# A change to a kernel

A Trainium2 kernel in raw Bass. Each change is traced through the code before it is run; then its result is given, and at the end why.

## The inputs

From the reference program:

~~~python
D_MODEL = 1024
BATCH = 1
SEQ = 1024
DEPTH = 1
EPS = 1e-6
POOL_WINDOWS = (2, 4, 8, 16)
POOL_GROUP = D_MODEL // 8
POOL_WIDTH = len(POOL_WINDOWS) * POOL_GROUP
DIL_PAIRS = ((128, 1), (512, 4), (2048, 16))
DIL_HEADS_PER_GROUP = 4
DIL_HEADS = len(DIL_PAIRS) * DIL_HEADS_PER_GROUP
DIL_HEAD_DIM = 64
DIL_QKV_WIDTH = DIL_HEADS * DIL_HEAD_DIM
DIL_OUT_WIDTH = DIL_HEADS_PER_GROUP * DIL_HEAD_DIM
REL_BUCKETS = 32
REL_MAX_DIST = 2048
SB_HEADS = 4
SB_HEAD_DIM = 128
SB_WIDTH = SB_HEADS * SB_HEAD_DIM
SB_BLOCK = 128
S5_WIDTH = D_MODEL // 2
S5_CH = 16
S5_GROUPS = S5_WIDTH // S5_CH
S5_STATE = 64
FFN_HIDDEN = ((8 * D_MODEL + 3 * 256 - 1) // (3 * 256)) * 256
N_BRANCHES = 4
IN_WIDTH = POOL_WIDTH + 3 * DIL_QKV_WIDTH + 3 * SB_WIDTH + S5_WIDTH
BRANCH_WIDTHS = (POOL_WIDTH, DIL_OUT_WIDTH, SB_WIDTH, S5_WIDTH)
BRANCH_WIDTH = sum(BRANCH_WIDTHS)
DN_HEAD_DIM = 128
DN_WIDTH = D_MODEL // 2
DN_HEADS = DN_WIDTH // DN_HEAD_DIM
SHORT_CONV = 4
GLA_VAL_DIM = 128
def setup_inputs(seed=0):
    out = dict(first_inputs(seed))
    for name, value in second_inputs(seed + 1).items():
        if name != "x":
            out[name + "_2"] = value
    return out
def setup_inputs(seed=0):
    import zlib
    import numpy as np
    out = dict(_drawn_inputs(seed))
    spreads = {}
    factors = {'pool_scale': 3.018,
     's5_a_re': 200.0,
     's5_a_im': 62.72,
     's5_log_dt': 64.0,
     's5_b_re': 64.0,
     's5_b_im': 64.0,
     's5_c_re': 64.0,
     's5_c_im': 64.0,
     'ffn_norm_g': 2.955}
    for name, (base, spread) in spreads.items():
        noise = np.random.default_rng([zlib.crc32(name.encode()), seed]).standard_normal(out[name].shape)
        drawn = base * np.exp(spread * noise) if base else spread * noise
        out[name] = jnp.asarray(drawn.astype(out[name].dtype))
    for name, factor in factors.items():
        out[name] = (out[name] * factor).astype(out[name].dtype)
    return out
~~~

## The kernel

This version passes the check below. Parts that the changes do not touch are left out, as marked.

~~~python
import math
import numpy as np
import concourse.bass as bass
from concourse import mybir
from concourse.alu_op_type import AluOpType as ALU
F32 = mybir.dt.float32
F32R = mybir.dt.float32r
I32 = mybir.dt.int32
ACT = mybir.ActivationFunctionType
AXX = mybir.AxisListType.X
T = 1024
NEG = -1.0e30
EPS = 1e-6
ALPHA = 2.0 ** 0.25
MAGIC = 12582912.0
FFN_CUT = (6, 8, 8)
PLAIN = (2, 3)
DILS = (1, 4, 16)
HN_ = (0, 2, 1, 3)
VCOLS = {}
_at = 0
for _n, _w in (("attn_g", 8), ("ffn_g", 8), ("fin_g", 8), ("ln0_g", 8), ("ln0_b", 8), ("ln1_g", 8), ("ln1_b", 8),
               ("ln2_g", 8), ("ln2_b", 8), ("pool_s", 4), ("s5_d", 4), ("c", 8), ("b_ada", 48), ("conv", 48),
               ("dn_g", 1), ("gla_bg", 2), ("gla_g", 1), ("fconv", 132), ("fconv_b", 44), ("alog", 4), ("dtb", 4),
               ("a_re", 16), ("a_im", 16), ("ldt", 16)):
    VCOLS[_n] = (_at, _w)
    _at += _w
NV = _at
def t5_buckets(dil):
    dist = np.arange(129) * dil
    df = np.maximum(dist, 1).astype(np.float32)
    large = 16 + (np.log(df / np.float32(16)) / np.float32(math.log(2048 / 16)) * np.float32(16)).astype(np.int32)
    large = np.minimum(large, 31)
    return np.where(dist < 16, dist, large)
def shape_constants():
    c = {}
    i = np.arange(128)
    c["ident"] = np.eye(128, dtype=np.float32)
    c["upper"] = (i[:, None] <= i[None, :]).astype(np.float32)
    c["negU"] = -(i[:, None] >= i[None, :]).astype(np.float32)
    c["mS"] = np.where(i[:, None] > i[None, :], 0.0, NEG).astype(np.float32)
    c["mT"] = np.where(i[:, None] <= i[None, :], 0.0, NEG).astype(np.float32)
    lev = np.zeros((7, 128, 128), np.float32)
    for l in range(7):
        s = 1 << l
        lev[l] = ((i[:, None] // s) % 2 == 1) & ((i[None, :] // s) == (i[:, None] // s) - 1)
    c["lev"] = np.concatenate([lev[0]] + [lev[l].T[:, i // (1 << l) % 2 == 1] for l in range(1, 7)], 1)
    c["mG"] = ((i[:, None] <= i[None, :]) & (i[:, None] // 64 == i[None, :] // 64)).astype(np.float32)
    c["scanm"] = np.broadcast_to((np.arange(T) % 64 != 0).astype(np.float32), (128, T))
    c["tpos"] = np.broadcast_to(np.arange(T, dtype=np.float32), (128, T))
    cnt = np.zeros((128, 4, 16), np.float32)
    for g, w in enumerate((2, 4, 8, 16)):
        cnt[:, g, :] = np.float32(1.0) / np.minimum(np.arange(16) + 1, w).astype(np.float32)
    c["cnt"] = cnt.reshape(128, 64)
    hot = np.zeros((32, 3, 384), np.float32)
    pen = np.full((128, 3, 384), NEG, np.float32)
    for g, d in enumerate(DILS):
        b = t5_buckets(d)
        for dist in range(129):
            hot[b[dist], g, dist + 127] = 1.0
            pen[:, g, dist + 127] = 0.0
    c["hot"] = np.concatenate([hot.reshape(32, 1152), np.zeros((96, 1152), np.float32)])
    c["pen"] = pen.reshape(128, 1152)[0:4]
    blk = np.where(i[:, None] // 64 == i[None, :] // 64, 0.0, NEG).astype(np.float32)
    c["blk"] = blk
    return {k: np.ascontiguousarray(v) for k, v in c.items()}
# ... lines 67 to 73 stand in the diff
for _hp in range(2):
    PROJ += [("gq", 16 + _hp), ("gk", 18 + _hp), ("gv", 20 + 2 * _hp), ("gv", 21 + 2 * _hp)]
    _h = 2 * _hp
    PROJ += [("q", _h), ("k", 4 + _h), ("v", 8 + _h)] + [("z", 12 + _h)] * (_hp == 0)
    PROJ += [("gz", 24 + _h), ("gz", 25 + _h)]
    PROJ += [("q", _h + 1), ("k", 5 + _h), ("v", 9 + _h)] + [("z", 12 + _h)] * (_hp == 1) + [("z", 13 + _h)]
def weight_plan():
    plan = []
    def tiles(name, fts, kt, k0=0):
        for ft in fts:
            plan.append((name, ft, k0, kt))
    def merge(b, kt, beside=()):
        for ft in range(9):
            if ft < 8 and (b, ft) not in EARLY:
                plan.append(("w_gate", b * 8 + ft, 0, 8))
            if ft == 1:
                plan.extend(("w_in", x, 0, 8) for x in beside)
            if ft:
                plan.append((f"w_br{b}", ft - 1, 0, kt))
    def ups(name, plain):
        tiles(name, [x for i in range(plain) for x in (i, i + 22)], 8)
        for i in range(plain, 22):
            tiles(name, (i, i + 22), 8)
            plan.extend((name + s, i, 0, 8) for s in ("_s12", "_s34"))
    tiles("w_in", range(34, 38), 8)
    tiles("w_gate", [8 * b + ft for b, ft in EARLY_S5], 8)
    tiles("w_glu", [x for i in range(4) for x in (i, i + 4)], 4)
    merge(3, 4)
    tiles("w_in", range(0, 4), 8)
    merge(0, 4)
    tiles("w_in", [4, 5], 8)
    for g in range(3):
        tiles("w_in", [10 + 2 * g, 11 + 2 * g, 16 + 2 * g, 17 + 2 * g] + ([6 + 2 * g, 7 + 2 * g] if g < 2 else []), 8)
    tiles("w_gate", [8 * b + ft for b, ft in EARLY_DIL], 8)
    merge(1, 2, (22, 26, 30))
    for h in range(1, 4):
        tiles("w_in", [22 + h, 26 + h, 30 + h], 8)
    tiles("w_gate", [8 * b + ft for b, ft in EARLY_SB], 8)
    merge(2, 4)
    tiles("w_out", range(8), 8)
    ups("w_up", PLAIN[0])
    k0 = 0
    for n in FFN_CUT:
        tiles("w_down", range(8), n, k0)
        k0 += n
    tiles("w_down", range(8), n, k0 - n)
    tiles("w_in2", [ft for _, ft in PROJ], 8)
    tiles("w_o", range(8), 8)
    tiles("w_o", range(8), 8)
    ups("w_up2", PLAIN[1])
    k0 = 0
    for n in FFN_CUT:
        tiles("w_down2", range(8), n, k0)
        k0 += n
    return plan
PLAN = weight_plan()
RING = 3
KEPT = len(PLAN) - 5
def place(i):
    return i % RING if i < KEPT else RING + i - KEPT
def is_sums(i):
    return PLAN[i][0].endswith(("_s12", "_s34"))
def last_sums(i):
    for j in range(i + 1, min(i + 4, len(PLAN))):
        if PLAN[j][0].endswith("_s34"):
            return j
def used_part(i):
    if i + 2 < len(PLAN) and PLAN[i + 2][0].endswith("_s34"):
        return slice(4, 8)
# ... lines 143 to 187 left out
class Signals:
    def __init__(self, new):
        self.new, self.sems, self.now, self.value, self.written = new, {}, {}, {}, False
    def count(self, kind, which, by):
        name = SEMAPHORE.get(kind, kind)
        n = self.now[name] = self.now.get(name, 0) + by
# ... lines 194 to 203 left out
    def land(self, kind, *which):
        return self.count(kind, which, 16)
    def at(self, kind, which):
        return SEMAPHORE.get(kind, kind), self.value[kind, which] if self.written else 0
class Counted:
    def then_inc(self, *a):
        return self
# ... lines 211 to 216 left out
    def dma_start(self, *a, **k):
        return self
# ... lines 219 to 242 left out
class Engine:
    def __init__(self, e, signals, own):
        self.e, self.signals, self.own, self.n, self.past, self.products = e, signals, own, 0, {}, 0
    def wait_ge(self, kind, *which):
        if (kind, which) == (self.own, (0,)):
            return
        name, value = self.signals.at(kind, which)
        if value > self.past.get(name, 0):
            self.e.wait_ge(self.signals.sems[name], value)
            self.past[name] = value
# ... lines 253 to 258 left out
    def next_product(self, name, ft, k0=0):
# ... lines 260 to 263 left out
class Pairs:
    def __init__(self, aps):
        self.aps, self.read_by, self.place = aps, {}, {}
    def take(self, pe, ring, name, *until):
        p = ring[0]
        ring.append(ring.pop(0))
        for x in self.read_by.get(p, ()):
# ... lines 271 to 276 left out
def build(nc, A, out, scr, spill, bsc, hid):
    from contextlib import ExitStack
    ctx = ExitStack()
    with ctx:
        sig = Signals(lambda kind: ctx.enter_context(nc.semaphore(kind)))
        give, land = sig.give, sig.land
# ... lines 283 to 341 left out
        def begin_sp(sp, name, ft, k0=0):
# ... lines 343 to 346 left out
        def begin_act(act, name, ft, k0=0):
# ... lines 348 to 351 left out
        def begin_dve(dve, name, ft, k0=0):
# ... lines 353 to 361 left out
        def half_steps(pe, i, ps, xs, hf, order=None, done=True, signal=None):
# ... lines 363 to 681 left out
        for hf in range(2):
# ... lines 683 to 698 left out
        def beside_pe(pe):
            def stream():
                for p, (name, ft) in enumerate(BESIDE):
                    done = ("s5_u", ft - 34) if name == "w_in" else ("gate", ft // 8, ft % 8)
# ... lines 703 to 708 left out
        def beside_act(act, slot):
            for kind, p in slot_events(slot, 6, 2):
# ... lines 711 to 713 left out
                else:
# ... lines 715 to 717 left out
                    else:
# ... lines 719 to 722 left out
                        act.e.activation(g_early, psum.of(BESIDE0 + p), ACT.Sigmoid).then_inc(*give("gate", ft // 8, ft % 8))
# ... lines 724 to 727 left out
        def beside_sp(sp, slot):
            for kind, p in slot_events(slot, 0, 0):
# ... lines 730 to 732 left out
                elif name == "w_gate" and p < len(BESIDE) - 1:
                    sp.wait_ge("gate", ft // 8, ft % 8)
                    sp.e.dma_start(spill[:, 18 + ft, :], g_early).then_inc(*land("gate_out", ft // 8, ft % 8))
# ... lines 736 to 1063 left out
            _, ada = COND[j0]
            for i in range(16):
                yield
                j = j0 + i // 8
                if i % 8 == 7:
                    for _ in range(2 if i < 8 else 5):
                        yield
                    ps = psum.take(pe, [3], f"ada{j}", ("mod", j))
                    pe.wait_ge("ada", j0, i)
                    for f in range(8):
                        ins = pe.e.matmul(ps[:, f:f + 1], ada[i // 8][:, f * 128:(f + 1) * 128], ones[:, 0:1], start=True, stop=True)
                    ins.then_inc(*give("ada_mm", j))
        SG = {3: [sgl[0], sgl[1]], 0: None, 1: None, 2: None}
        BEFORE = {0: 3, 1: 0, 2: 1}
        KT = {3: 4, 0: 4, 1: 2, 2: 4}
        def gate_buffer(b, ft):
            if b == 3:
                return g_early if ft == 0 else SG[3][(ft - 1) % 2]
            return SG[b][ft % 2]
        def merge_pe(pe, b, ys, branch=None, beside=iter(())):
            def gate(ft):
                if (b, ft) not in EARLY:
                    product(pe, dense, "w_gate", b * 8 + ft, XN, ("gate", b, ft))
            if b != 3:
                gate(0)
            for ft in range(8):
                if ft < 7:
                    gate(ft + 1)
                if ft == 0 and branch:
                    branch(pe)
                next(beside, None)
                product(pe, dense, f"w_br{b}", ft, ys, ("merged", 3, ft) if b == 3 else ("br", b, ft))
                next(beside, None)
                next(beside, None)
            for _ in beside:
                pass
        def merge_act(act, b, clear, branch=None, done=None):
            def gate(ft):
                if (b, ft) in EARLY:
                    return
                i = begin_act(act, "w_gate", b * 8 + ft)
                act.wait_ge("prod", i)
                if ft - 2 >= (1 if b == 3 else 0):
                    act.wait_ge("merged", b, ft - 2)
                else:
                    act.wait_ge(*clear)
                act.e.activation(gate_buffer(b, ft), psum.of(i), ACT.Sigmoid).then_inc(*give("gate", b, ft))
            if b != 3:
                gate(0)
            for ft in range(8):
                if ft < 7:
                    gate(ft + 1)
                if ft == 0 and branch:
                    branch(act)
                begin_act(act, f"w_br{b}", ft)
                if done:
                    done(act, ft)
        def merge_dve(dve, b, branch=None, beside=iter(()), done=None):
            def gate(ft):
                if (b, ft) not in EARLY:
                    begin_dve(dve, "w_gate", b * 8 + ft)
            if b != 3:
                gate(0)
            for ft in range(8):
                if ft < 7:
                    gate(ft + 1)
                if ft == 0 and branch:
                    branch(dve)
                next(beside, None)
# ... lines 1133 to 1139 stand in the diff
                    dve.e.tensor_tensor(g, psum.of(i), g, ALU.mult).then_inc(*give("br", b, ft))
                    dve.wait_ge("br", b, ft)
                    dve.wait_ge("merged", BEFORE[b], ft)
                    dve.e.tensor_tensor(merged[:, ft, :], merged[:, ft, :], g, ALU.add).then_inc(*give("merged", b, ft))
                next(beside, None)
                next(beside, None)
                if done:
                    done(dve, ft)
            for _ in beside:
                pass
        def merge_sp(sp, b, clear, branch=None, beside=iter(())):
            def gate(ft):
                if (b, ft) not in EARLY:
                    begin_sp(sp, "w_gate", b * 8 + ft)
                elif (b, ft) not in RESIDENT:
                    if ft - 2 >= (1 if b == 3 else 0):
                        sp.wait_ge("merged", b, ft - 2)
# ... lines 1157 to 1163 stand in the diff
                if ft < 7:
                    gate(ft + 1)
                if ft == 0 and branch:
                    branch(sp)
                next(beside, None)
                begin_sp(sp, f"w_br{b}", ft)
                next(beside, None)
                next(beside, None)
            for _ in beside:
                pass
        def early_pe(pe, ring, gates):
            for b, ft in gates:
                yield from product_steps(pe, ring, "w_gate", 8 * b + ft, XN, ("gate", b, ft))
        def early_act(act, gates, into, clear, tables=None):
            for n, (b, ft) in enumerate(gates):
                i = begin_act(act, "w_gate", 8 * b + ft)
                for _ in range(7):
                    yield
                act.wait_ge("prod", i)
                act.wait_ge("gate_out", *gates[n - 1]) if n else act.wait_ge(*clear)
                act.e.activation(into, psum.of(i), ACT.Sigmoid).then_inc(*give("gate", b, ft))
                if tables:
                    act.e.preload_act_table_set(tables)
                yield
        def early_dve(dve, gates):
            for b, ft in gates:
                begin_dve(dve, "w_gate", 8 * b + ft)
                for _ in range(8):
                    yield
        def early_sp(sp, gates, into):
            for b, ft in gates:
                begin_sp(sp, "w_gate", 8 * b + ft)
                for _ in range(8):
                    yield
                if (b, ft) not in RESIDENT:
                    sp.wait_ge("gate", b, ft)
                    sp.e.dma_start(spill[:, 18 + 8 * b + ft, :], into).then_inc(*land("gate_out", b, ft))
        PADW = 16
        cnt = mem("cnt", work_at, [128, 64])
        pw = mem("pw", work_at + 256, [128, 4, 128])
        psets = [[mem("pool", work_at + 2304 + (3 * a + b) * 4160, [128, PADW + T]) for b in range(3)] for a in range(2)]
        pool_top = work_at + 2304 + 6 * 4160
        SG[0] = [tile("sg", pool_top + n * TB) for n in range(2)]
        YPOOL = [(Y[0][:, f, :], Y[1][:, f, :], ("yp_lo", f)) for f in range(4)]
        def window_tiles(g):
            u, s, s2 = psets[g % 2]
            src, dst = u, s
            for _ in range(g + 1):
                src, dst = dst, (s2 if dst is s else s)
            return u, s, s2, src, dst
        def pool_sp(sp):
            sp.wait_ge("merged", 3, 7)
            sp.wait_ge("mod", 1)
            sp.e.dma_start(cnt, A["c_cnt"]).then_inc(*land("c_cnt"))
            sp.e.dma_start(pw, A["pool_w"]).then_inc(*land("c_pw"))
            for g in range(4):
                begin_sp(sp, "w_in", g)
        def pool_pe(pe):
            for g in range(5):
                if g < 4:
                    product(pe, dense, "w_in", g, XN, ("pool_u", g))
                if 1 <= g < 4:
                    pool_mix_pe(pe, g - 1)
        def pool_mix_pe(pe, g):
            dst = window_tiles(g)[4]
            ps = psum.take(pe, dense, f"pmix{g}", ("pool_y", g))
            pe.wait_ge("c_pw")
            pe.wait_ge("pool_m", g, 2)
            for h in range(2):
                ins = pe.e.matmul(ps[:, h * 512:(h + 1) * 512], pw[:, g, :], dst[:, PADW + h * 512:PADW + (h + 1) * 512], start=True, stop=True)
# ... lines 1234 to 1643 left out
        def sb_sp(sp):
# ... lines 1645 to 1650 left out
            drive([early_sp(sp, EARLY_SB, sbv)])
        def sb_pe(pe):
# ... lines 1653 to 1688 left out
            for p in range(2, 8):
                bank.read_by[p] = [x for x in psum.read_by.get(p // 2, ())]
# ... lines 1691 to 1695 left out
            for h in range(4):
                side = qkv(h + 1) if h < 3 else early_pe(pe, ring, EARLY_SB)
# ... lines 1698 to 1717 left out
        def sb_act(act):
# ... lines 1719 to 1771 left out
            for h in range(4):
                side = qkv(h + 1) if h < 3 else early_act(act, EARLY_SB, sbv, ("sb_vT", 3), "natural_log_exp_and_others")
# ... lines 1774 to 1805 left out
        def sb_dve(dve):
# ... lines 1807 to 1859 left out
            for h in range(4):
                side = qkv(h + 1) if h < 3 else early_dve(dve, EARLY_SB)
# ... lines 1862 to 1975 left out
        def as_banks():
            for p in range(3):
                bank.read_by[2 * p] = bank.read_by[2 * p + 1] = psum.read_by.get(p, ())
        def as_pairs():
            for p in range(4):
                psum.read_by[p] = bank.read_by.get(2 * p, ()) + bank.read_by.get(2 * p + 1, ())
# ... lines 1982 to 2202 left out
        def ffn1_pe(pe):
# ... lines 2204 to 2219 left out
            for ft in range(8):
                down_half(pe, 1, ft, 1, hs, ft == TOTAL and (lambda: ln0_total_pe(pe)))
# ... lines 2222 to 2263 left out
                            ln0_first_act(act, k)
                        act.wait_ge("f1_x", LAST, k, hf)
                        if ft == 0:
                            act.wait_ge("f1_h", 21)
                        if k >= 2:
                            act.wait_ge("t1_add", k - 1, hf)
                        act.e.activation((tail_tmp if k else tail_sq)[:, half[hf]], X2[:, k, half[hf]], ACT.Square).then_inc(*give("t1_sq", k, hf))
        def tail_pool(pool):
            for hf in range(2):
                t = tail_sq[:, half[hf]]
                for k in range(1, 8):
                    pool.wait_ge("t1_sq", k, hf)
                    pool.wait_ge("t1_add", k - 1, hf) if k > 1 else pool.wait_ge("t1_sq", 0, hf)
                    pool.e.tensor_tensor(t, t, tail_tmp[:, half[hf]], ALU.add).then_inc(*give("t1_add", k, hf))
        def ffn1_dve(dve, before_root):
            def times(i):
                u = FUV[i % 2]
                dve.wait_ge("f1_val", i)
                dve.wait_ge("f1_silu", i)
                dve.e.tensor_tensor(u, u, FSG[i % 2], ALU.mult).then_inc(*give("f1_h", i))
            for i in range(PLAIN[0]):
                j = begin_dve(dve, "w_up", i)
                if i == 0:
                    before_root()
                    dve.wait_ge("f1_root")
                dve.wait_ge("prod", j)
                dve.e.tensor_tensor(FSG[i % 2], psum.of(j), rstd1, ALU.mult).then_inc(*give("f1_gate", i))
                j = begin_dve(dve, "w_up", 22 + i)
                if i == 0:
                    for x in (3, 2):
                        sum_lo(dve, 1, x)
                dve.wait_ge("prod", j)
                dve.e.tensor_tensor(FUV[i % 2], psum.of(j), rstd1, ALU.mult).then_inc(*give("f1_val", i))
                if i == 0:
                    sum_lo(dve, 1, 4)
                if i < PLAIN[0] - 1:
                    times(i)
                    hidden_lo(dve, 1, i, FUV[i % 2])
            for i in range(PLAIN[0], 22):
                begin_dve(dve, "w_up", i)
                s, u = FSG[i % 2], FUV[i % 2]
                if i == PLAIN[0]:
                    sum_lo(dve, 1, 1)
                    times(i - 1)
                else:
                    finish(i - 1, dve, times)
                begin_dve(dve, "w_up", 22 + i)
                c11_dve(dve, 1, i, s[:, half[0]])
                hidden_lo(dve, 1, i - 1, FUV[(i - 1) % 2])
                begin_dve(dve, "w_up_s12", i)
                u2_dve(dve, 1, i)
                begin_dve(dve, "w_up_s34", i)
                results_dve(dve, 1, i, s[:, half[1]], u[:, half[0]])
                dve.wait_ge("sv_c12", 1, i)
                dve.e.tensor_tensor(s, s, rstd1, ALU.mult).then_inc(*give("f1_gate", i))
            for c, k0, n in PARTS[:LAST]:
                for ft in range(8):
                    j = begin_dve(dve, "w_down", ft, k0)
                    if c == 0 and ft == 0:
                        finish(21, dve, times)
                        hidden_lo(dve, 1, 21, FUV[1])
                    dve.wait_ge("prod", j)
                    dve.wait_ge("f1_x", c - 1, ft) if c else dve.wait_ge(f"away{ft}", "in", 1)
                    dve.e.tensor_tensor(X2[:, ft, :], psum.of(j), X2[:, ft, :], ALU.add).then_inc(*give("f1_x", c, ft))
            comb_dve(dve)
            c, k0, n = PARTS[LAST]
            for hf in range(2):
                x, t = X2[:, :, half[hf]], tail_sum[hf]
                for ft in range(8):
# ... lines 2333 to 2338 stand in the diff
                    dve.wait_ge("prod", j)
                    dve.wait_ge("f1_x", LAST - 1, ft)
                    dve.e.tensor_tensor(x[:, ft, :], psum.of(j)[:, half[hf]], x[:, ft, :], ALU.add).then_inc(*give("f1_x", LAST, ft, hf))
                    dve.wait_ge("f1_x", LAST, ft, hf)
                    if ft == 0:
                        dve.e.tensor_scalar(t, x[:, 0, :], vec("fin_g", 0), None, ALU.mult).then_inc(*give("t1_sum", 0, hf))
# ... lines 2345 to 2350 stand in the diff
            dve.e.tensor_tensor(u, u, rstd1, ALU.mult).then_inc(*give("f1_val", i))
            times(i)
        def ffn2_pe(pe):
            first = [opened(pe, dense, "w_up2", ft, ("f2_raw", v, i)) for ft, v, i in ((0, 0, 0), (22, 1, 0), (1, 0, 1))]
            norm = ln1_second_pe(pe)
            for i, ps in first:
                for _ in half_steps(pe, i, ps, HX2, 0, done=False):
                    next(norm, None)
            for _ in norm:
                pass
            drive([half_steps(pe, i, ps, HX2, 1) for i, ps in first[:2]])
            drive([half_steps(pe, i, ps, HX2, 1) for i, ps in first[2:]])
            for i in range(1, PLAIN[1]):
                if i > 1:
                    product(pe, dense, "w_up2", i, WHOLE2, ("f2_raw", 0, i))
                product(pe, dense, "w_up2", 22 + i, WHOLE2, ("f2_raw", 1, i))
            as_banks()
            for i in range(PLAIN[1], 22):
                seven_pe(pe, 2, i)
            as_pairs()
            for c in range(LAST):
                down_pe(pe, 2, c)
            hs = hidden_of(2, LAST)
            for ft in range(8):
                down_half(pe, 2, ft, 0, hs)
            for ft in range(8):
                down_half(pe, 2, ft, 1, hs, ft == TOTAL and (lambda: ln_total_pe(pe, "ln2")))
                ln_first_pe(pe, "ln2", ft, GUV[0], ("t2_sum", 7))
                if ft == SHIFT:
                    ln_sum_pe(pe, "ln2", 1, GUV[0], ("t2_sum", SHIFT - 1))
        def down_half(pe, f, ft, hf, hs, inside=None):
            c, k0, n = PARTS[LAST]
            again = ("again", ft) if (f, hf) == (2, 1) else None
            if again:
                i = len(PLAN) - 8 + ft
                ps = psum.take(pe, dense, again, ("f2_x", LAST, ft, hf))
            else:
                i, ps = opened(pe, dense, DOWN[f], ft, (f"f{f}_x", LAST, ft, hf), k0=k0)
            steps = half_steps(pe, i, ps, [(hi, lo, (ready, ready)) for hi, lo, ready in hs], hf, signal=again)
            if inside:
                next(steps)
                next(steps)
                inside()
            drive([steps])
        def tap(act, v, i):
            ft = 22 * v + i
            if i:
                act.wait_ge("f2_h", i - 1)
            act.e.activation(GCB[v], GSG[v][:, FPAD:], ACT.Identity, scale=vec("fconv", 88 + ft), bias=vec("fconv_b", ft)).then_inc(*give("f2_tap", v, i))
        def ffn2_act(act):
            _, _, ga, ba = COMB[1]
            def silu(i):
                act.wait_ge("f2_conv", 0, i)
                act.e.activation(GCB[0], GCB[0], ACT.Silu).then_inc(*give("f2_silu", i))
            plain = [(i, v) for i in range(PLAIN[1]) for v in range(2)]
            j = begin_act(act, "w_up2", 0)
            ln1_second_act(act)
            for n, (i, v) in enumerate(plain):
                act.wait_ge("prod", j)
                raw = psum.of(j)
                if n + 1 < len(plain):
                    j = begin_act(act, "w_up2", plain[n + 1][0] + 22 * plain[n + 1][1])
                else:
                    begin_act(act, "w_up2", PLAIN[1])
                    sum_hi(act, 2, 1)
                    p1_act(act, 2, PLAIN[1])
                act.wait_ge("f2_conv", v, i - 1) if i else act.wait_ge("f2_zero", v)
                act.e.copy(GSG[v][:, FPAD:], raw).then_inc(*give("f2_raw", v, i))
                act.wait_ge("f2_raw", v, i)
# ... lines 2420 to 2444 left out
            for c, k0, n in PARTS:
                for ft in range(16 if c == LAST else 8):
# ... lines 2447 to 2458 left out
                    if ft >= 8:
                        ln_first_act(act, "ln2", ft - 8, lrstd[2], X1)
                        for k in SHIFTED.get(ft - 8, ()):
# ... lines 2462 to 2602 left out
        SCALED = {4: (0, 1, 2), 5: (3, 4, 5), 6: (6, 7)}
# ... lines 2604 to 2621 left out
        TOTAL = 4
# ... lines 2623 to 2625 left out
        def ln_first_act(act, ln, slot, rstd, X):
# ... lines 2627 to 2629 left out
            elif slot == TOTAL:
                ln_root_act(act, ln, 0, rstd)
            for k in SCALED.get(slot - 1, ()):
                ln_last_act(act, ln, k, 0, X)
        def ln_first_dve(dve, ln, slot, mu, rstd, X, *ready):
            if slot == 1:
                ln_mu_dve(dve, ln, 0, mu)
            for k in ADDED.get(slot, ()):
# ... lines 2638 to 2641 left out
            for k in SCALED.get(slot, ()):
                ln_scale_dve(dve, ln, k, 0, rstd, X)
            if ln == "ln1":
                for k in SCALED.get(slot - 2, ()):
# ... lines 2646 to 2672 left out
            inverse_root(act, L0[hf][6], bank.of(f"rfin{hf}"), T, ("rfin", hf), tables=False)
        def ln0_square_act(act, k, hf):
            act.wait_ge("ln0_c", k, hf)
            if hf and k >= 4:
                act.wait_ge("ln0_ss", k - 4, hf)
            act.e.activation(L0[1][k % 4] if hf else ln0_squares[k], X2[:, k, half[hf]], ACT.Square).then_inc(*give("ln0_sq", k, hf))
        def ln0_root_act(act, hf):
            act.e.preload_act_table_set("natural_log_exp_and_others")
            act.wait_ge("ln0_w", hf)
            inverse_root(act, L0[hf][5], L0[hf][5], T, ("ln0_root", hf), tables=False)
        def ln0_last_act(act, k, hf):
            gs, bs = COMB[0][0:2]
            t = L0[hf][k % 4]
            act.wait_ge("cmb", 0)
            if k >= 4:
                act.wait_ge("ln0_lo", k - 4, hf)
            act.wait_ge("ln0_x", k, hf)
            act.e.activation(t, X2[:, k, half[hf]], ACT.Identity, scale=gs[:, k:k + 1], bias=bs[:, k:k + 1]).then_inc(*give("ln0_m", k, hf))
            act.wait_ge("ln0_m", k, hf)
            hi_of(act, XH[0][:, k, half[hf]], t, "ln0_hi", k, hf)
        def ln0_mu_dve(dve, hf):
            dve.wait_ge("ln0_s", hf)
            dve.e.tensor_scalar(L0[hf][4], bank.of(f"ln0_s{hf}"), 1.0 / T, None, ALU.mult).then_inc(*give("ln0_mu", hf))
            dve.wait_ge("ln0_mu", hf)
        def ln0_centre_dve(dve, k, hf):
            dve.wait_ge("f1_x", LAST, k, hf)
            x = X2[:, k, half[hf]]
            dve.e.scalar_tensor_tensor(x, x, vec("fin_g", k), L0[hf][4], ALU.mult, ALU.subtract).then_inc(*give("ln0_c", k, hf))
        def ln0_var_dve(dve, hf):
            m, w, rf = L0[hf][4:7]
            dve.wait_ge("rfin", hf)
            dve.wait_ge("ln0_c", 7, hf)
            dve.e.tensor_tensor(m, rf, rf, ALU.mult).then_inc(*dve.step())
            dve.wait_ge(*dve.last)
            dve.wait_ge("ln0_ss", 7, hf)
            dve.e.tensor_tensor(w, bank.of(f"ln0_ss{hf}"), m, ALU.mult).then_inc(*give("ln0_w", hf))
        def ln0_factor_dve(dve, hf):
            w, rf = L0[hf][5:7]
            dve.wait_ge("ln0_root", hf)
            dve.e.tensor_tensor(w, w, rf, ALU.mult).then_inc(*dve.step())
            dve.wait_ge(*dve.last)
        def ln0_scale_dve(dve, k, hf):
            x = X2[:, k, half[hf]]
            dve.wait_ge("ln0_sq", k, hf)
            dve.e.tensor_tensor(x, x, L0[hf][5], ALU.mult).then_inc(*give("ln0_x", k, hf))
        def ln0_lo_dve(dve, k, hf):
            dve.wait_ge("ln0_hi", k, hf)
            lo_of(dve, XH[1][:, k, half[hf]], L0[hf][k % 4], XH[0][:, k, half[hf]], "ln0_lo", k, hf)
        def ln0_first_pe(pe, slot):
            if slot == 0:
                ln0_sum_pe(pe, 0)
            elif slot == 1:
                ln0_rfin_pe(pe, 0)
        def ln0_first_act(act, slot):
            if slot in (1, 2):
                for k in range(4 * slot - 4, 4 * slot):
                    ln0_square_act(act, k, 0)
                if slot == 2:
                    ln0_rfin_act(act, 0)
            elif slot == TOTAL:
                ln0_root_act(act, 0)
            for k in SCALED.get(slot - 1, ()):
                ln0_last_act(act, k, 0)
        def ln0_first_dve(dve, slot):
            if slot == 1:
                ln0_mu_dve(dve, 0)
            for k in ADDED[2] if slot == 2 else ():
                ln0_add_dve(dve, k)
            if slot in (1, 2):
# ... lines 2742 to 2753 stand in the diff
            ln0_sum_pe(pe, 1)
            for _ in range(5):
                yield
            for k in range(8):
                ln0_square_pe(pe, k, 1)
                if k == 1:
                    ln0_rfin_pe(pe, 1)
                if k % 2:
                    yield
        def ln0_second_act(act):
            for k in range(8):
                ln0_square_act(act, k, 1)
                if k == 3:
                    ln0_rfin_act(act, 1)
            ln0_root_act(act, 1)
# ... lines 2769 to 2776 stand in the diff
            ln0_var_dve(dve, 1)
            ln0_factor_dve(dve, 1)
            for k in range(9):
                if k < 8:
                    ln0_scale_dve(dve, k, 1)
                if k:
                    ln0_lo_dve(dve, k - 1, 1)
        m_addr = heap
        upper = mem("upper", y_at + 2 * TB, [128, 128])
        mS = mem("mS", y_at + 8704, [128, 128])
        mT = mem("mT", y_at + 9216, [128, 128])
        lev = mem("lev", y_at + 9728, [128, 512])
        abt = mem("abt", y_at + 13312, [128, 8, 8])
        beta, la, t1_, gl, G, nG, eG, kl = (mem("g", y_at + 13568 + 128 * n, [128, 8, 4]) for n in range(8))
        na = mem("na", y_at + 14592, [128, 4])
        fl = lambda z: z.rearrange("p a b -> p (a b)")
        ft_at = y_at + 14656
        FT = [[tile("FT", ft_at + (2 * h + n) * TB) for n in range(2)] for h in range(4)]
        mG = mem("mG", ft_at + 10 * TB, [128, 128])
        g2 = mem("g2", ft_at + 10 * TB + 512, [128, 256])
        wk_at = ft_at + 10 * TB + 1536
        wk = [tile("wk", wk_at + n * TB) for n in range(4)]
        VT = [mem("VT", heap + n * TB, [128, 8, 128]) for n in range(4)]
        O0 = PLAN.index(("w_o", 0, 0, 8))
        at_heap, at_ft, at_g, at_a = (lambda n: heap + n * TB), (lambda n: ft_at + n * TB), (lambda n: ft_at + (8 + n) * TB), y_at + TB
        WK_USES = []
        for kind, ft in PROJ:
            if kind in ("q", "k"):
                WK_USES += [("raw", ft, ("conv", ft)), ("sq", ft, ("unit", ft))]
            elif kind == "v":
                WK_USES += [("v", ft, ("tok", ft)), ("raw", ft, ("conv", ft))]
            elif kind == "z":
                WK_USES += [("z", ft, (f"away{ft - 12}", 0))]
            elif kind == "gv":
                WK_USES += [("v", ft, ("tok", ft))]
        WK_AT = {u[0:2]: n for n, u in enumerate(WK_USES)}
        def work_tile(kind, ft):
            return wk[WK_AT[kind, ft] % 4]
        def work_free(eng, kind, ft):
            n = WK_AT[kind, ft]
            if n >= 4:
                eng.wait_ge(*WK_USES[n - 4][2])
        def proj_dst(ft):
            h = ft % 4
            return FT[h][0] if ft < 4 else FT[h][1] if ft < 8 else work_tile("v", ft)
        GQ = [tile("gq", at_ft(4)), tile("gq", at_ft(0))]
        GK = [tile("gk", at_ft(5)), tile("gk", at_ft(1))]
        GV = [mem("gv", at_ft(6), [128, 8, 256]), mem("gv", at_ft(2), [128, 8, 256])]
        gb_ = [tile("gb", at_g(0)), tile("gb", at_heap(0))]
        gA = [tile("gA", at_g(1)), tile("gA", at_heap(1))]
        gB = [tile("gB", at_a), tile("gB", at_heap(7))]
        kdt = [mem("kdt", x, [128, 8, 128]) for x in (at_heap(2), at_a)]
        GS = [mem("GS", at_heap(4), [128, 16, 128]) for _ in range(2)]
        gat = [mem("gat", x, [128, 2, 8, 128]) for x in (at_heap(6), at_g(0))]
        scanm = [tile("scanm", at_heap(3)), tile("scanm", at_heap(6))]
        gbl, gel = ([mem("gbl", wk_at + 4 * TB + 128 * hp + 64 * n, [128, 16]) for hp in range(2)] for n in range(2))
        GZ = [[tile("gz", at_heap(3)), tile("gz", at_ft(5))], [tile("gz", at_heap(6)), tile("gz", at_heap(0))]]
        GR = [[tile("gr", at_g(0)), tile("gr", at_heap(4))], [tile("gr", at_heap(5)), tile("gr", at_heap(4))]]
        GO = [[gA[hp], gB[hp]] for hp in range(2)]
        GHI = [[tile("ghi", x, F32R) for x in p] for p in ((at_heap(3), at_ft(5)), (at_heap(6), at_heap(0)))]
        GLO = [[tile("glo", x, F32R) for x in p] for p in ((at_g(1), at_a), (at_heap(1), at_heap(7)))]
        G_STEPS = ("gate", "sum", "exp", "kd", "kT", "at", "st0", "st1", "o", "sq", "root", "d", "parts")
        G_FROM = (2, 16)
        ST1_IN = {start + G_STEPS.index("st1"): hp for hp, start in enumerate(G_FROM)}
        def gla_steps(eng, gla, slot, skip=()):
            for hp in range(2):
                if 0 <= slot - G_FROM[hp] < len(G_STEPS) and G_STEPS[slot - G_FROM[hp]] not in skip:
                    gla(eng, hp, G_STEPS[slot - G_FROM[hp]])
        def away_landed(eng, hp):
# ... lines 2846 to 2849 left out
        def gla_pe(pe, hp, step):
# ... lines 2851 to 2881 left out
            if step == "gate":
# ... lines 2883 to 2909 left out
        def gla_act(act, hp, step):
            b, tA, tB = gb_[hp], gA[hp], gB[hp]
            if step == "gate":
# ... lines 2913 to 2931 left out
            elif step == "kT":
                away_landed(act, hp)
                if hp == 0:
                    act.wait_ge("lane2", "spill")
# ... lines 2936 to 2957 left out
        def gla_dve(dve, hp, step):
# ... lines 2959 to 2998 left out
            elif step == "kT":
                away_landed(dve, hp)
                if hp == 0:
                    for k in range(4, 8):
                        dve.wait_ge(f"lane{k}", "spill")
# ... lines 3004 to 3034 left out
        def store_heads(sp, hp):
            for hh in range(2):
                n = 2 * hp + hh
                sp.wait_ge("ox_lo", 4 + n, 0)
                sp.e.dma_start(spill[:, 12 + n, :], GLO[hp][hh].bitcast(F32)).then_inc(*land(f"away{4 + n}", "lo"))
                sp.e.dma_start(spill[:, 22 + n, :], GHI[hp][hh].bitcast(F32)).then_inc(*land(f"away{8 + n}", "hi"))
        def unparked(sp, n):
            x = PARKED[n].rearrange("p a b -> p (a b)") if n >= 4 else PARKED[n]
            sp.e.dma_start(x, spill[:, 16 + n, :]).then_inc(*land(f"lane{n}", "unpark"))
        def proj_sp(sp):
            puts = iter(range(8))
            for slot, (kind, ft) in enumerate(PROJ):
# ... lines 3047 to 3052 left out
                else:
                    for _ in range(PUTS.get(slot, 0)):
                        k = next(puts)
                        sp.wait_ge("put", k)
                        sp.e.dma_start(spill[:, k, :], X2[:, k, :]).then_inc(*land(f"lane{k}", "spill"))
                if kind == "z":
                    sp.wait_ge("z_out", ft)
                    sp.e.dma_start(spill[:, 8 + ft - 12, :], work_tile("z", ft)).then_inc(*land(f"away{ft - 12}", 0))
                if slot == 2:
                    sp.wait_ge("lane3", "spill")
# ... lines 3063 to 3068 left out
                for n in PARK_AT.get(slot, ()):
                    x = PARKED[n].rearrange("p a b -> p (a b)") if n >= 4 else PARKED[n]
                    sp.wait_ge(*PARK_OF[n])
                    sp.e.dma_start(spill[:, 16 + n, :], x).then_inc(*land(f"lane{n}", "park"))
# ... lines 3073 to 3084 left out
        def proj_pe(pe):
# ... lines 3086 to 3122 left out
            for slot, (kind, ft) in enumerate(PROJ):
                gla_steps(pe, gla_pe, slot, ("st1",) if slot > 2 else ("gate",))
                if slot == 2:
# ... lines 3126 to 3129 left out
                    gla_pe(pe, 0, "gate")
# ... lines 3131 to 3148 left out
        def proj_act(act):
# ... lines 3150 to 3157 left out
            def projected(slot):
# ... lines 3159 to 3162 left out
                for _ in range(PUTS.get(slot, 0)):
# ... lines 3164 to 3238 left out
        def proj_dve(dve):
# ... lines 3240 to 3287 left out
            def token(ft):
                dve.wait_ge("tok", ft)
                if ft < 16:
                    h = ft - 8
                    if h < 2:
                        dve.wait_ge(f"lane{h}", "spill")
# ... lines 3294 to 3477 left out
        def delta_sp(sp):
            for h in range(4):
                sp.wait_ge("rc_o", 3, h)
                sp.e.dma_start(zD[h][:, :, 0:512], spill[:, 8 + h, :].rearrange("p (a b) -> p a b", a=2)).then_inc(*land(f"away{h}", "back"))
            for n in range(4):
                sp.wait_ge("pp_tx", (2, 6)[n // 2], 6)
                sp.wait_ge(f"away{8 + n}", "hi")
                sp.e.dma_start(XH[0][:, 4 + n, :].bitcast(F32), spill[:, 22 + n, :]).then_inc(*land(f"away{8 + n}", "back"))
            for n in range(4):
                sp.wait_ge("pp_tx", (3, 7)[n // 2], 6)
                sp.wait_ge(f"away{4 + n}", "lo")
                sp.e.dma_start(XH[1][:, 4 + n, :].bitcast(F32), spill[:, 12 + n, :]).then_inc(*land(f"away{4 + n}", "back"))
# ... lines 3490 to 3606 left out
        def delta_pe(pe):
            for p in range(4):
                bank.read_by[2 * p] = bank.read_by[2 * p + 1] = psum.read_by.get(p, ())
# ... lines 3610 to 3716 left out
        def o_sp(sp):
            for k in range(8):
# ... lines 3719 to 3723 left out
                sp.e.dma_start(X1[:, k, :], spill[:, k, :]).then_inc(*land(f"lane{k}", "back"))
            for ft in range(16):
                begin_sp(sp, "w_o", ft % 8)
                for k in SCALED.get(ft - 8, ()):
                    sp.wait_ge("ln1_x", k, 0)
                    store_x_half(sp, k, 0)
        def o_pe(pe, begun):
# ... lines 3731 to 3738 left out
            for hf in range(2):
                for ft in range(0 if hf else 2, 8):
                    i, ps = opened(pe, dense, "w_o", ft, ("x1", ft, hf))
                    steps = half_steps(pe, i, ps, OX, hf, order=O_ORDER)
                    if hf and ft == TOTAL:
# ... lines 3744 to 3806 left out
        def ln2_shift_dve(dve, slot):
# ... lines 3808 to 3812 left out
            for k in SHIFTED.get(slot, ()):
                ln_centre_dve(dve, "ln2", k, 1, lmu[2], X1, "f2_x", LAST)
            for k in {6: range(1, 5), 7: range(5, 7)}.get(slot, ()):
# ... lines 3816 to 4004 left out
def kernel(**inputs):
# ... lines 4006 to 4012 left out
    spill = nc.dram_tensor("spill", (128, 50, T), F32, kind="Internal").ap()
    bsc = nc.dram_tensor("bsc", (4, 3, 384), F32, kind="Internal").ap()
    hid = nc.dram_tensor("hid", (128, 52, T), F32, kind="Internal").ap()
    build(nc, A, out, scr, spill, bsc, hid)
# ... lines 4017 to 4019 left out
~~~

## The check

Each version is built for the chip and then run in the instruction-level simulator with its race detector on. The run must end, and the outputs must be finite and agree with the reference within bounds. A version can fail by a data race, a semaphore race, a deadlock, NaN or inf, wrong values, a read of memory that it has not written, or a refusal by the build. The simulator fills memory that was never written with NaN and refuses most reads of bytes that still belong to an earlier tile.

## Change 1, to the kernel above

~~~diff
--- before.py
+++ after.py
@@ -67,7 +67,7 @@
 CONST_SHAPES = {k: v.shape for k, v in shape_constants().items()}
 EARLY_S5 = ((3, 2), (3, 4), (3, 6), (0, 0), (0, 2), (0, 4), (0, 6), (1, 0), (1, 6), (2, 6), (3, 0))
 EARLY_DIL = ((1, 2), (1, 4))
-EARLY_SB = ((2, 2), (2, 4), (2, 0))
+EARLY_SB = ((2, 2), (2, 4), (2, 3), (2, 0))
 RESIDENT = ((3, 0), (2, 0))
 EARLY = EARLY_S5 + EARLY_DIL + EARLY_SB
 PROJ = [("small", 28)]
@@ -1133,7 +1133,7 @@
                 i = begin_dve(dve, f"w_br{b}", ft)
                 g = gate_buffer(b, ft)
                 dve.wait_ge("prod", i)
-                dve.wait_ge("gate_in" if (b, ft) in EARLY and (b, ft) not in RESIDENT else "gate", b, ft)
+                dve.wait_ge(f"gate_in{ft % 2}" if (b, ft) in EARLY and (b, ft) not in RESIDENT else "gate", b, ft)
                 if b == 3:
                     dve.e.tensor_tensor(merged[:, ft, :], psum.of(i), g, ALU.mult).then_inc(*give("merged", b, ft))
                 else:
@@ -1157,7 +1157,7 @@
                     else:
                         sp.wait_ge(*clear)
                     sp.wait_ge("gate_out", b, ft)
-                    sp.e.dma_start(gate_buffer(b, ft), spill[:, 18 + 8 * b + ft, :]).then_inc(*land("gate_in", b, ft))
+                    sp.e.dma_start(gate_buffer(b, ft), spill[:, 18 + 8 * b + ft, :]).then_inc(*land(f"gate_in{ft % 2}", b, ft))
             if b != 3:
                 gate(0)
             for ft in range(8):
@@ -2333,6 +2333,8 @@
                     if hf and ft == 3:
                         for k in ADDED[3]:
                             ln0_add_dve(dve, k)
+                    if hf and ft == TOTAL:
+                        ln0_var_dve(dve, 0)
                     j = begin_dve(dve, "w_down", ft, k0)
                     if hf:
                         ln0_first_dve(dve, ft)
@@ -2345,6 +2347,8 @@
                     else:
                         dve.wait_ge("t1_sum", ft - 1, hf)
                         dve.e.scalar_tensor_tensor(t, x[:, ft, :], vec("fin_g", ft), t, ALU.mult, ALU.add).then_inc(*give("t1_sum", ft, hf))
+                    for k in SCALED.get(ft - 1, ()) if hf else ():
+                        ln0_lo_dve(dve, k, 0)
         def finish(i, dve, times):
             u = FUV[i % 2]
             dve.wait_ge("sv_c22", 1, i)
@@ -2742,12 +2746,9 @@
                 for k in range(4 * slot - 4, 4 * slot):
                     ln0_centre_dve(dve, k, 0)
             elif slot == TOTAL:
-                ln0_var_dve(dve, 0)
                 ln0_factor_dve(dve, 0)
             for k in SCALED.get(slot, ()):
                 ln0_scale_dve(dve, k, 0)
-            for k in SCALED.get(slot - 2, ()):
-                ln0_lo_dve(dve, k, 0)
         def ln0_second_pe(pe):
             for _ in range(5):
                 yield
@@ -2769,8 +2770,6 @@
             for k in range(8):
                 ln0_last_act(act, k, 1)
         def ln0_second_dve(dve):
-            ln0_lo_dve(dve, 6, 0)
-            ln0_lo_dve(dve, 7, 0)
             ln0_mu_dve(dve, 1)
             for k in range(8):
                 ln0_centre_dve(dve, k, 1)
~~~

### Trace

1. Hunks in order.
 - `EARLY_SB` gains (2,3) between (2,4) and (2,0). This touches `PLAN`, `sbv`, spill slot 18+16+3 = 37, and the `gate` and `gate_out` counts.
 - In `merge_dve` the wait becomes `gate_in{ft % 2}`.
 - In `merge_sp` the load signals `gate_in{ft % 2}`.
 - In the last `w_down` chunk with hf=1, `ln0_var_dve(dve, 0)` moves ahead of `begin_dve` at ft = TOTAL = 4. It touches `L0[0][4..6]` and the bank of `ln0_ss0`.
 - At the end of the same loop body, `ln0_lo_dve(k, 0)` runs for `SCALED.get(ft - 1)`. It touches `L0[0][k % 4]`, `XH[0]` and `XH[1]`.
 - `ln0_first_dve` loses var and lo, and `ln0_second_dve` loses lo(6) and lo(7).

2. Does the weight plan stay consistent? `tiles("w_gate", ... EARLY_SB)` emits four tiles, 2, 4, 3, 0. `merge(2, 4)` skips any gate in `EARLY`, so it emits gate 1, br0..br3, gate 5, br4, br5, gate 7, br6, br7. The total length is unchanged, so `KEPT` and `place` move nothing later. All four `early_*` functions iterate the same tuple, and the four `gate(ft)` functions in the merge test the same `EARLY`. The engines agree on the order.

3. One tile, `sbv`, carries four gates. ACT for (2,2) waits `clear` = ("sb_vT", 3). For n = 1, 2, 3 it waits `gate_out` of the previous gate. SP waits `gate`, then stores, landing `gate_out`. Trip n=2: the sigmoid of (2,3) follows the landing of (2,4), and its store goes to slot 37. Trip n=3: (2,0) waits the landing of (2,3); it is in `RESIDENT` and is still last, so it stays in the buffer. No two `gate_out` stores of this group are in flight together, so each full 16 belongs to one store.

4. Could slot 37 hold something else? The gate range is 18 + 8*b + ft, at most 49, and spill has 50 slots, so 37 is in bounds and inside the range laid out for gates. The printed other writers there (`spill[:, 22 + n, :]`, `16 + n`) belong to the second layer. Left-out lines cannot be checked.

5. The h = 3 side stream of `sb_*` grows from 24 to 32 yields. SP uses `drive([early_sp(...)])`. Whether the other three loops exhaust `side` is in left-out lines, so nothing is concluded against it.

6. Merge for b = 2, buffers `SG[2][ft % 2]`. SP at ft=1: gate(2) waits ("merged", 2, 0) and `gate_out`, then loads into `SG[2][0]`. At ft=2: gate(3) waits ("merged", 2, 1) and loads slot 37 into `SG[2][1]`. DVE's last read of that buffer is the add that gives merged(2,1), so the overwrite is ordered. At ft=3: gate(4) waits merged(2,2). ACT's gate(5) waits merged(2,3) before writing `SG[2][1]`. Both reuse edges close.

7. Can two loads share a semaphore in flight? The load of (2,2) may still be running when (2,3) is issued, because merged(2,1) says nothing about (2,2) landing only if DVE ran ahead. DVE is in order and takes ft=1 before ft=2, so the overlap is real. The Trainium skill's DMA page says two DMAs in flight on one semaphore can fill each other's count. The parity names remove this: (2,2) increments `gate_in0`, (2,3) increments `gate_in1`. On `gate_in0`, (2,4) waits merged(2,2), which follows DVE's wait for (2,2). All older early gates have even ft and keep their chain under the name `gate_in0`. `gate_in1` has one increment of 16. Does (2,4)'s `gate_out` wait matter, being a smaller count than (2,3)'s? It is already met, and `past` skips it correctly.

8. Can SP's stop at gate(3) hang? merged(2,1) needs br1, whose `begin_sp` precedes gate(3) on SP. ACT has no gate(2), (3) or (4) to stall on. PE goes on to br1 and DVE gives merged(2,1).

9. The moved `ln0_var_dve`. It waits `rfin` (ACT, slot 2), `ln0_c` 7 (DVE, slot 2) and `ln0_ss` 7. The last evidently belongs to `ln0_total_pe`, which PE runs inside `down_half` for ft=4, after two steps of that very product. If `begin_dve(ft=4)` prepared product 4's own weights, DVE would wait on PE and PE on DVE. The body of `begin_dve` is left out.

10. A test of that from printed passing code. `ffn2_pe` runs half 0 of `w_up2` 0, 22 and 1, and only then half 1 of the first two. `ffn2_act` does `begin_act(w_up2, 0)`, then `act.wait_ge("prod", j)` for product 0, and only after that `begin_act` for 22. PE therefore completes half 0 of the next two products before ACT begins them. So ACT's begin cannot be what prepares its own product; any preparation runs two ahead, which suits `RING = 3` and `PLAN[i + 2]` in `used_part`. The same lead on DVE means `begin_dve(4)` serves product 6, and product 4 was served at ft=2. The cycle of step 9 then has no edge. This is inferred for DVE, though strongly.

11. Data in var: m overwrites mu in `L0[0][4]` after `ln0_c` 7. The product m is followed by `dve.wait_ge(*dve.last)`, and w is signalled as `ln0_w`. ACT's root waits `ln0_w`; factor stays at slot 4 and waits `ln0_root`. The multiply into w has one PSUM input, which is legal.

12. The moved lo calls. `SCALED` = {4: 0,1,2; 5: 3,4,5; 6: 6,7}. End of ft=5 does lo 0..2, ft=6 does 3..5, ft=7 does 6,7. ACT's `ln0_last_act` runs `SCALED.get(slot - 1)`: slot 5 does 0..2, slot 6 does 3..5, slot 7 does 6,7. lo(2) waits hi(2), which needs `ln0_x` 2 from DVE slot 4: done. ACT k=4 at slot 6 waits lo(0), given at the end of ft=5; k=7 waits lo(3), given at the end of ft=6. lo(5) needs hi(5), which needs lo(1): given. No cycle. ACT's `f1_x` wait for k=5 is met, since DVE gives f1_x 5 before lo.

13. Is `XH[1]` written earlier than PE permits? lo(0) formerly ran at slot 6, after the wait for product 5 and before that for product 6; now it runs at the end of ft=5, in the same interval. lo 6 and 7 follow product 7, as before. All eight lo calls occur exactly once, so nothing is dropped for `ln0_second_act`, whose k=0 does not use `L0[0]`.

14. Weighing. The riskiest new access is the load of (2,3) into `SG[2][1]` beside a load of (2,2); ("merged", 2, 1) and `gate_in{ft % 2}` close it. The riskiest wait is var ahead of `begin_dve`, which the two-ahead preparation of step 10 closes. Remaining doubt lies in the left-out drain of `side` and in `begin_dve`. The forecast is a pass.

Verdict before the run: it passes the check (chance of passing: 82 in 100).

### Result

The version passed the check. It also gave the right result on a Trainium2 chip.

## Why change 1 passed

A near version failed with a semaphore race:

~~~text
SemaphoreRace: DVE (I-22334) waits for semaphore $209 gate_in >= 192, which can be met by SP (I-27078) (incremented it to 192) and also by SP (I-27083) (incremented it to 208): on hardware the wait may pass after either.
~~~

From that version to this one:

~~~diff
--- before.py
+++ after.py
@@ -1134,5 +1134,5 @@
                 g = gate_buffer(b, ft)
                 dve.wait_ge("prod", i)
-                dve.wait_ge("gate_in" if (b, ft) in EARLY and (b, ft) not in RESIDENT else "gate", b, ft)
+                dve.wait_ge(f"gate_in{ft % 2}" if (b, ft) in EARLY and (b, ft) not in RESIDENT else "gate", b, ft)
                 if b == 3:
                     dve.e.tensor_tensor(merged[:, ft, :], psum.of(i), g, ALU.mult).then_inc(*give("merged", b, ft))
@@ -1158,5 +1158,5 @@
                         sp.wait_ge(*clear)
                     sp.wait_ge("gate_out", b, ft)
-                    sp.e.dma_start(gate_buffer(b, ft), spill[:, 18 + 8 * b + ft, :]).then_inc(*land("gate_in", b, ft))
+                    sp.e.dma_start(gate_buffer(b, ft), spill[:, 18 + 8 * b + ft, :]).then_inc(*land(f"gate_in{ft % 2}", b, ft))
             if b != 3:
                 gate(0)
~~~

The easiest place to break was the new load of gate (2,3). `merge_sp` issues it after `merged` (2,1). DVE gives that signal at ft=1, before its own wait for gate (2,2) at ft=2, so both loads can be in flight.

In the near version both landed on `gate_in`. Counting non-resident early gates in load order gives three for b=3, four for b=0 and four for b=1. Gate (2,2) is therefore the twelfth load, 12 × 16 = 192, and (2,3) the thirteenth, 208. Those are the values in the message, so I-27078 is likely the (2,2) load, I-27083 the (2,3) load and I-22334 DVE's wait at ft=2.

The rule is in the message, and the Trainium skill's DMA page agrees: DMAs in flight on one semaphore can fill each other's count.

`land(f"gate_in{ft % 2}", b, ft)` and the matching wait separate them. `gate_in1` receives only (2,3). On `gate_in0` the next load, (2,4), waits `merged` (2,2), which DVE gives only after its wait for (2,2). The data were never at risk from buffer reuse: (2,3) goes to `SG[2][1]`, whose last reader precedes `merged` (2,1).

The trace in hindsight. The forecast was right. Step 7 decided it: the loads overlap and the parity names keep their counts apart.

One clause there is false: "says nothing about (2,2) landing only if DVE ran ahead". No running ahead is needed, since DVE always gives `merged` (2,1) before it waits for (2,2). The conclusion drawn is still right.

These recounts hold: slot 37, eight lo calls, 24 to 32 yields on SP, ACT and DVE (PE's `product_steps` is not printed).

Step 5 left the drain of `side` open, and steps 9 and 10 rested on the left-out bodies of `begin_dve` and `opened`, with ACT's lead carried over to DVE by inference. The pass settles that neither hangs in the simulator; how `begin_dve` works inside stays unseen.

To carry over. When a change adds a DMA load to a stream that shares one semaphore, check whether the wait before its issue implies that the previous load has landed or that the consumer has already waited for it; if it implies neither, and the consumer waits for the previous load's own count rather than only for the total of both, the two loads need separate semaphores or a further wait between them.
